# A change to a kernel

A Trainium2 kernel in raw Bass. Each change is traced through the code before it is run; then its result is given, and at the end why.

## The inputs

From the reference program:

~~~python
D_MODEL = 1024
BATCH = 1
SEQ = 512
DEPTH = 2
GLA_HEADS = 4
GLA_DK = 64
GLA_DV = 128
GLA_GATE_RANK = 16
GLA_GATE_TEMP = 16.0
GLA_CHUNK = 64
NSA_HEADS = 8
NSA_KV_GROUPS = 2
NSA_HPG = NSA_HEADS // NSA_KV_GROUPS
NSA_DH = 64
NSA_CMP_BLOCK = 32
NSA_CMP_STRIDE = 16
NSA_CMP_HIDDEN = 128
NSA_SEL_BLOCK = 64
NSA_TOPN = 16
NSA_WINDOW = 512
NSA_QBLOCK = 128
NSA_BRANCHES = 3
SGU_WIDTH = 2 * D_MODEL
SGU_GROUPS = 8
SGU_CHUNK = 128
FFN_HIDDEN = 4 * D_MODEL
NORM_EPS = 1e-6
NEG_BIG = -1e30
POS_BIG = 1e30
EVEN_PROJ_SIZES = (GLA_HEADS * GLA_DK, GLA_HEADS * GLA_DK, GLA_HEADS * GLA_DV, GLA_GATE_RANK, GLA_HEADS * GLA_DV, NSA_HEADS * NSA_DH, NSA_KV_GROUPS * NSA_DH, NSA_KV_GROUPS * NSA_DH, NSA_KV_GROUPS * NSA_DH, NSA_KV_GROUPS * NSA_DH, NSA_KV_GROUPS * NSA_DH, NSA_KV_GROUPS * NSA_DH, NSA_HEADS * NSA_BRANCHES)
EVEN_PROJ_WIDTH = sum(EVEN_PROJ_SIZES)
EVEN_MIX_WIDTH = GLA_HEADS * GLA_DV + NSA_HEADS * NSA_DH
DEPTH_2 = 1
HEAD_DIM = 64
N_HEADS_B = 4
def setup_inputs(seed=0):
    out = dict(first_inputs(seed))
    for name, value in second_inputs(seed + 1).items():
        if name != "x":
            out[name + "_2"] = value
    return out
def setup_inputs(seed=0):
    import zlib
    import numpy as np
    out = dict(_drawn_inputs(seed))
    spreads = {}
    factors = {'nsa_gate_b': 4.701,
     'o_ln_g': 3.8,
     'o_ln_b': 8.0,
     'b_ada_2': 6.216,
     'norm_mix_2': 8.0,
     'norm_ffn_2': 8.0,
     'norm_final_2': 2.781}
    for name, (base, spread) in spreads.items():
        noise = np.random.default_rng([zlib.crc32(name.encode()), seed]).standard_normal(out[name].shape)
        drawn = base * np.exp(spread * noise) if base else spread * noise
        out[name] = jnp.asarray(drawn.astype(out[name].dtype))
    for name, factor in factors.items():
        out[name] = (out[name] * factor).astype(out[name].dtype)
    return out
~~~

## The kernel

This version passes the check below. Parts that the changes do not touch are left out, as marked.

~~~python
from contextlib import ExitStack
import numpy as np
import concourse.bass as bass
from concourse import mybir
F32 = mybir.dt.float32
F32R = mybir.dt.float32r
I32 = mybir.dt.int32
ALU = mybir.AluOpType
ACT = mybir.ActivationFunctionType
AX = mybir.AxisListType
P = 128
SEQ, D = 512, 1024
NT = SEQ // P
DK = D // P
# ... lines 15 to 17 left out
HD = 64
# ... lines 19 to 33 left out
        self.engine, self.semaphore, self.n = engine, semaphore, 0
    def link(self, instruction):
        instruction.then_inc(self.semaphore, 1)
        self.n = self.n + 1
        self.engine.wait_ge(self.semaphore, self.n)
# ... lines 39 to 45 left out
        self.first, self.count, self.unit, self.done, self.per = first, count, unit, done, per
E_IN = ("small", "gq", "gk", "gv0", "kc", "gv1", "nq0", "nq1", "ks_kw", "vs_vw", "gr0", "gr1")
def plan():
    order = [("e_in", len(E_IN), 2), ("e_out", 4, 0),
# ... lines 50 to 54 left out
             ("s_qk", 6, 2), ("s_va", 3, 2), ("s_small", 1, 1), ("s_qkb", 2, 2), ("s_vb", 1, 2),
# ... lines 56 to 64 left out
def program(nc, A, out):
    S, N_TILES, N_UNITS = plan()
# ... lines 67 to 81 left out
    with ctx:
        def sb(name, shape, dt=F32):
            return ctx.enter_context(nc.sbuf_tensor(name, shape, dt))
        KB_ = 256
        h = sb("h", [P, NT, D])
        w_raw = sb("w_raw", [P, 2, TILE])
        w_hi = sb("w_hi", [P, 2, TILE], F32R)
        w_lo = sb("w_lo", [P, 2, TILE], F32R)
        g1_row = sb("g1_row", [P, D])
        g2_row = sb("g2_row", [P, D])
        ident = sb("ident", [P, P])
        ones = sb("ones", [P, P])
        causal = sb("causal", [P, P])
        cols = sb("cols", [P, 174])
        col_bias = sb("col_bias", [P, 2, DK])
        col_mod = sb("col_mod", [P, 4, DK])
        small = sb("small", [P, 64])
        ss = sb("ss", [P, 16])
        rstd = sb("rstd", [P, 16])
        neg_half = sb("neg_half", [P, 1])
        att_stat = sb("att_stat", [P, 2, 16])
        chunk_decay = sb("chunk_decay", [P, 2, 8])
        branch_gate = sb("branch_gate", [P, NT, NG_COLS])
        col_gain = cols[:, 0:48].rearrange("p (g k) -> p g k", g=6)
        c_col = cols[:, 48:56]
        b_ada_col = cols[:, 56:104]
        ln_g_col = cols[:, 104:120]
        ln_b_col = cols[:, 120:136]
        b_gate = cols[:, 136:138]
# ... lines 111 to 116 stand in the diff
            stack = ExitStack()
            if at_kb:
                arena[0] += 1
                stack.enter_context(nc.sbuf_tensor(f"pad{arena[0]}", [P, int(at_kb * KB_)], F32))
            t = stack.enter_context(nc.sbuf_tensor(name, shape, dt))
            stack.close()
            return t
        W_, M_, R_, E_, X_, Y_ = 0, 4, 20, 24, 34, 66
        work = place("work", [P, 2, SEQ], W_)
        const_rows = place("const_rows", [P, 2, P], W_)
# ... lines 127 to 140 left out
        v_sw = place("v_sw", [P, NT, 4, HD], Y_ + 52)
# ... lines 142 to 148 left out
        cmp_x = place("cmp_x", [P, 2, 8, 2, CMP_N], W_)
        v_cmp = place("v_cmp", [P, NT, 2, HD], W_)
        gn_sum = place("gn_sum", [P, SEQ], W_ + 2)
# ... lines 152 to 161 left out
        cmp_w2 = place("cmp_w2", [P, 2, HD], R_ + 1.5)
# ... lines 163 to 183 left out
        gate_t = place("gate_t", [P, 2 * DK, SEQ], Y_)
        bias_near = place("bias_near", [P, SLOTS, 256], Y_ + 24)
        bias_far = place("bias_far", [P, 2, SLOTS, 224], Y_ + 28)
        q_kb = place("q_kb", [P, 4, SEQ], Y_ + 36)
        f_tmp = place("f_tmp", [P, SEQ], Y_ + 44)
# ... lines 189 to 194 stand in the diff
        yt_lo = place("yt_lo", [P, 4, SEQ], Y_ + 56, F32R)
        mg_hi = place("mg_hi", [P, DK, SEQ], X_, F32R)
        mg_lo = place("mg_lo", [P, DK, SEQ], X_ + 16, F32R)
        col_no = place("col_no", [P, 260], Y_ + 48, I32)
# ... lines 199 to 202 left out
        ps = ctx.enter_context(nc.psum_tensor("ps", [P, 8, 512], F32))
# ... lines 204 to 234 left out
        f_made, f_sum, up_ready = sem("f_made"), sem("f_sum"), sem("up_ready")
        a_scored, a_maxed, a_exped, a_turned, a_copied, a_valued, a_normed, a_rowed, a_taken = (sem(x) for x in (
            "a_scored", "a_maxed", "a_exped", "a_turned", "a_copied", "a_valued", "a_normed", "a_rowed", "a_taken"))
        mg_ready, upa_gated = sem("mg_ready"), sem("upa_gated")
        far_turned, far_ready = sem("far_turned"), sem("far_ready")
# ... lines 240 to 279 left out
        DENSE_E = 2 * E_IN.index("gr0")
# ... lines 281 to 290 left out
        S_UNITS = [(dil_, it, t, half) for dil_ in (True, False) for it in range(2) for t in range(NT) for half in range(2)]
        N_S = len(S_UNITS)
        class Filler:
            def __init__(self):
                self.units = []
                for name, kind in (("s_small", "small"), ("s_qkb", "turned"), ("s_vb", "straight"), ("s_gate", "turned"),
# ... lines 297 to 302 left out
                self.first = S["s_small"].unit
                before, after = DK, (4, 4)
                n = len(self.steps) - before - sum(after)
                self.bounds = [0, before] + [before + n * (u + 1) // N_S for u in range(N_S)]
# ... lines 307 to 331 left out
        def _(sp):
# ... lines 333 to 411 left out
            n = S["s_small"].first
# ... lines 413 to 430 left out
        def _(pool):
            chain = Chain(pool, pool_chain)
            nc.gpsimd.memset(ident[:, :], 0.0).then_inc(pool_chain, 1)
# ... lines 434 to 440 left out
            chain.link(nc.gpsimd.affine_select(out=ident[:, :], in_=ident[:, :], compare_op=ALU.not_equal, fill=1.0,
# ... lines 442 to 444 left out
            nc.gpsimd.memset(ones[:, :], 1.0).then_inc(consts_made, 1)
            n_squares = [0]
            def rstds(count):
                for _ in range(count):
# ... lines 449 to 452 left out
                    chain.link(nc.gpsimd.tensor_scalar(ss[:, c:c + 1], ss[:, c:c + 1], EPS, None, ALU.add))
# ... lines 454 to 465 left out
            nc.gpsimd.tensor_tensor(w_lo[:, 1, :], w_raw[:, 1, :], w_hi[:, 1, :].bitcast(F32),
                                    ALU.subtract).then_inc(w_lo_ready, 1)
# ... lines 468 to 475 left out
            for hd in range(GLA_HEADS):
                pool.wait_ge(bank_free, 4 + DENSE_E + hd + 1)
                pool.wait_ge(gn_done, hd + 1)
                nc.gpsimd.tensor_tensor(o_gla[:, hd, :], o_gla[:, hd, :], e_t[:, 4 + hd, :], ALU.mult).then_inc(gla_value, 1)
# ... lines 480 to 494 left out
            def ada_use(cc, k):
# ... lines 496 to 502 left out
                add = nc.gpsimd.tensor_tensor(ada_acc[:, cc % 2, :], ada_acc[:, cc % 2, :], ada_w[:, s, :], ALU.add)
# ... lines 504 to 524 left out
            nc.gpsimd.iota(col_no[:, 0:256], pattern=[[1, 256]], base=0, channel_multiplier=0).then_inc(f_made, 1)
            nc.gpsimd.iota(col_no[:, 256:257], pattern=[[0, 1]], base=0, channel_multiplier=1).then_inc(f_made, 1)
            for f in range(DK):
                pool.wait_ge(bank_free, 4 + S["s_upb"].unit + f + 1)
                nc.gpsimd.tensor_tensor(gate_of(f), gate_of(f), gate_of(DK + f),
                                        ALU.add).then_inc(y_value, 1)
# ... lines 531 to 533 left out
        def _(act):
# ... lines 535 to 725 left out
            def in_between(x):
# ... lines 727 to 752 left out
                if x == 16:
                    act.wait_ge(gla_oe, 8)
                    for hd in range(GLA_HEADS):
                        o = nc.scalar.activation(gn_square[:, hd, :], o_gla[:, hd, :], ACT.Square)
# ... lines 757 to 790 left out
            def gla_high(hd):
                act.wait_ge(gla_value, hd + 1)
                nc.scalar.activation(gla_hi[:, hd, :], o_gla[:, hd, :], ACT.Copy).then_inc(gla_hi_ready, 1)
# ... lines 794 to 898 left out
            for i in range(6):
                if i:
                    split_next(st, i, 0, i // 2)
                for f in range(2):
# ... lines 903 to 911 left out
                    nc.scalar.activation(dst, src, ACT.Copy, scale=HD ** -0.5 if u < 6 else 1.0).then_inc(bank_free, 1)
# ... lines 913 to 921 left out
            def keep_far(x):
                st = S["s_va"]
                act.wait_ge(mm_done, st.done + 2 + x + 1)
                if x >= 2:
                    act.wait_ge(far_turned, x - 1)
# ... lines 927 to 929 left out
            def take_far(x):
                act.wait_ge(far_turned, x + 1)
                nc.scalar.activation(v_ab[:, :, 256 + P * x:256 + P * (x + 1)],
                                     ps[:, 4 + x, :].rearrange("p (r c) -> p r c", r=4), ACT.Copy).then_inc(far_ready, 1)
# ... lines 934 to 937 left out
            take_far(0)
            keep_far(2)
            take_far(1)
            keep_far(3)
            def exp_scores(u):
                s = u % 2
                dil_, it, t, half = S_UNITS[u]
                a, b = (256 - P * min(2, t + 1), SEQ) if dil_ else (0, P * (t + 1))
                st_ = att_stat[:, s, 8 * (u // 2 % 2):8 * (u // 2 % 2) + 8]
                act.wait_ge(a_maxed, u + 1)
                if u >= 2:
                    act.wait_ge(a_turned, u - 1)
                nc.scalar.activation(s_prob[:, s, a:b], ps[:, s, a:b], ACT.Exp, scale=-1.0, bias=st_[:, 1:2],
                                     accum_out=st_[:, 2:3]).then_inc(a_exped, 1)
# ... lines 952 to 959 left out
            def take_filled(j):
# ... lines 961 to 963 left out
                if kind == "small":
                    fa = f_row[0:4, :]
                    nc.scalar.activation(fa, src[0:4, :], ACT.Identity, bias=b_forget[:, 0:1])
# ... lines 967 to 970 left out
                elif name == "s_qkb":
                    nc.scalar.activation(q_kb[:, 2 * i + f, :], src, ACT.Copy,
                                         scale=HD ** -0.5 if i == 0 else 1.0).then_inc(bank_free, 1)
                elif kind == "straight":
                    nc.scalar.activation(v_ab[:, 2 * f:2 * f + 2, 768:1024], src.rearrange("p (t c) -> p t c", t=2),
                                         ACT.Copy).then_inc(bank_free, 1)
                elif name == "s_gate":
                    nc.scalar.activation(gate_of(2 * i + f), src, ACT.Tanh, scale=0.5).then_inc(bank_free, 1)
# ... lines 979 to 991 stand in the diff
                copy_turned(u)
                if u + 2 < N_S:
                    exp_scores(u + 2)
            for phase in range(N_S, N_S + 3):
# ... lines 996 to 1031 left out
        def _(dve):
            chain = Chain(dve, dve_chain)
            def split_lo(n, slot):
                dve.wait_ge(w_hi_ready, n + 1)
                nc.vector.tensor_tensor(w_lo[:, slot, :], w_raw[:, slot, :], w_hi[:, slot, :].bitcast(F32),
                                        ALU.subtract).then_inc(w_lo_ready, 1)
            def split_next(st, i, q):
                if isinstance(i, int) and st.first + i + 1 >= N_TILES:
                    return
                split_lo(i + (st.first + 1), (st.first + q + 1) % 2)
# ... lines 1042 to 1051 left out
            def first_lo():
                for k in range(DK):
                    dve.wait_ge(x_hi_ready, k + 1)
                    nc.vector.scalar_tensor_tensor(x_lo[:, k, :], ps[:, k, :], col_gain[:, 0, k:k + 1],
                                                   x_hi[:, k, :].bitcast(F32), ALU.mult, ALU.subtract).then_inc(x_ready, 1)
            def turned_lo(p, a):
                for k in range(DK):
                    hi, dst = x_hi[:, k, 256 * a:256 * a + 256], x_lo[:, k, 256 * a:256 * a + 256]
                    dve.wait_ge(x_hi_ready, x_base(p, a) + k + 1)
                    if p >= 4:
                        o = nc.vector.tensor_tensor(dst, work[:, k % 2, 0:256], hi.bitcast(F32), ALU.subtract)
                    else:
                        o = nc.vector.scalar_tensor_tensor(dst, turned_piece(p, a, k), col_gain[:, p, k:k + 1],
                                                           hi.bitcast(F32), ALU.mult, ALU.subtract)
                    o.then_inc(x_ready, 1)
            def split_counted(n):
                dve.wait_ge(w_lo_ready, n)
                split_lo(n, n % 2)
# ... lines 1070 to 1073 left out
            def post(pass_no, e, partial, row_no, p):
                n = S[HEADS[p]].first
                dve.wait_ge(rows_loaded, 16 * row_no)
                for a in range(2):
# ... lines 1078 to 1080 left out
                    for t in (2 * a, 2 * a + 1):
# ... lines 1082 to 1086 left out
                        nc.vector.scalar_tensor_tensor(h[:, t, :], m[:, t, :], rstd[:, c:c + 1], h[:, t, :],
                                                       ALU.mult, ALU.add).then_inc(h_ready, 1)
# ... lines 1089 to 1095 left out
            def add_sum(pass_no, t):
                dve.wait_ge(mm_done, sum_done(pass_no, t))
                nc.vector.tensor_tensor(m[:, t, :], m[:, t, :], bank_pair(t), ALU.add).then_inc(m_added, 1)
# ... lines 1099 to 1105 left out
            split_lo(0, 0)
            first_lo()
            def gate_sums():
                dve.wait_ge(e_masks, 1)
                for b_ in range(2):
                    dve.wait_ge(gla_pre, b_ + 1)
                    chain.link(nc.vector.tensor_scalar(cum[:, b_, :], cum[:, b_, :], 0.0, None, ALU.min))
                    chain.link(nc.vector.tensor_tensor(cum[:, b_, :], cum[:, b_, :], t1[:, b_, :], ALU.subtract))
                    chain.link(nc.vector.tensor_scalar(cum[:, b_, :], cum[:, b_, :], 1.0 / 16.0, None, ALU.mult))
                    chain.link(nc.vector.tensor_tensor_scan(cum[:, b_, :], keep[:, :], cum[:, b_, :], 0.0,
                                                            ALU.mult, ALU.add))
                    c3 = cum[:, b_, :].rearrange("p (n c) -> p n c", c=CH)
                    nc.vector.tensor_tensor(k_end[:, b_, :].rearrange("p (n c) -> p n c", c=CH),
                                            c3[:, :, CH - 1:CH].broadcast_to([P, 8, CH]), c3,
                                            ALU.subtract).then_inc(gla_log, 1)
# ... lines 1121 to 1127 left out
            def cmp_blocks(step):
# ... lines 1129 to 1131 left out
                for g in range(2):
                    src = x_c[:, 2 * x + g, :].rearrange("p (c s) -> p s c", s=CMP_STRIDE)
                    o = nc.vector.tensor_tensor(
                        cmp_x[:, step % 2, :, g, :], src[:, 0:CMP_STRIDE:2, part:part + CMP_N],
                        cmp_pos[:, x, 8 * part:8 * part + 8].unsqueeze(2).broadcast_to([P, 8, CMP_N]), ALU.add)
# ... lines 1137 to 1145 left out
            def next_states(v):
                b_, t = divmod(v, 4)
                dve.wait_ge(gla_ds, v + 1)
                for c in range(2 if t < 3 else 1):
                    n = 2 * t + c
                    chain.link(nc.vector.scalar_tensor_tensor(
                        state[:, b_, n + 1, :], state[:, b_, n, :], chunk_decay[:, b_, n:n + 1],
                        ps[:, 5 + c, 0:P], ALU.mult, ALU.add))
                dve.sem_inc(gla_s, 1)
            def cmp_max(w):
# ... lines 1156 to 1158 left out
                add = nc.vector.tensor_tensor(
                    part, ps[:, 7, :].rearrange("p (t h c) -> p h t c", h=4, t=NT),
                    cmp_add[:, :, :].unsqueeze(1).broadcast_to([P, 4, NT, 32]), ALU.add)
                chain.link(add)
                flat = part.rearrange("p h t c -> p (h t) c")
                chain.link(nc.vector.tensor_reduce(stat, flat, AX.X, ALU.max))
                nc.vector.tensor_tensor(flat, flat, stat.unsqueeze(2).broadcast_to([P, 16, 32]),
                                        ALU.subtract).then_inc(cmp_less, 1)
            def cmp_scale(w):
# ... lines 1168 to 1171 left out
                chain.link(nc.vector.tensor_tensor(part, part, cmp_one[:, :, :].unsqueeze(1).broadcast_to([P, 4, NT, 32]),
                                                   ALU.mult))
                chain.link(nc.vector.tensor_reduce(stat, flat, AX.X, ALU.add))
# ... lines 1175 to 1180 left out
                nc.vector.tensor_tensor(flat, flat, stat.unsqueeze(2).broadcast_to([P, 16, 32]),
                                        ALU.mult).then_inc(cmp_ready, 1)
            def gn_scale(hd):
                dve.wait_ge(gn_spread, hd + 1)
                nc.vector.scalar_tensor_tensor(o_gla[:, hd, :], o_gla[:, hd, :], gla_norm[:, hd:hd + 1], ps[:, 3 + hd, :],
                                               ALU.mult, ALU.mult).then_inc(gn_done, 1)
            def in_between(x):
                if x == 2:
                    gate_sums()
                if x == 3:
                    dve.wait_ge(e_loaded, 16 * 3)
                    dve.wait_ge(bank_free, 4 + 3)
                    nc.vector.tensor_tensor(branch_gate[:, :, :], branch_gate[:, :, :],
                                            gate_rows[:, :].unsqueeze(1).broadcast_to([P, NT, NG_COLS]),
                                            ALU.add).then_inc(gates_added, 1)
# ... lines 1196 to 1222 left out
                if x == 19:
                    for hd in range(GLA_HEADS):
                        gn_scale(hd)
            for x in range(DENSE_E):
                if x % 2 == 0 and x:
                    n = x // 2 + 1
                    split_lo(n, n % 2)
# ... lines 1230 to 1232 left out
            def n_max(u, z):
# ... lines 1234 to 1237 left out
                nc.vector.tensor_tensor_reduce(
                    out=scores, in0=scores, in1=n_causal[:, SEQ - nk:SEQ], scale=-1.0, scalar=3.0e38,
                    op0=ALU.add, op1=ALU.min, accum_out=n_stat(u)[:, z:z + 1]).then_inc(n_maxed, 1)
            def n_scale(u):
                it, t, half = N_UNITS_E[u]
                hd, nk, st_ = 2 * it + half, P * (t + 1), n_stat(u)
                dve.wait_ge(n_exped, 2 * u + 2)
                chain.link(nc.vector.reciprocal(st_[:, 4:6], st_[:, 2:4]))
                for z in range(2):
                    part = n_prob[:, u % 2, z, 0:nk]
                    nc.vector.tensor_scalar(part, part, st_[:, 4 + z:5 + z], branch_gate[:, t, 3 * hd + 1 + z:3 * hd + 2 + z],
                                            ALU.mult, ALU.mult).then_inc(n_scaled, 1)
            def n_take(pair):
# ... lines 1251 to 1255 left out
                nc.vector.tensor_tensor(lo, src, hi.bitcast(F32), ALU.subtract).then_inc(n_taken, 1)
            def gate_r(x):
                hd = x - DENSE_E
                if hd == 0:
                    dve.wait_ge(bank_free, 4 + DENSE_E)
                dve.wait_ge(r_tanh, hd + 1)
                nc.vector.scalar_tensor_tensor(e_t[:, 4 + hd, :], e_t[:, 4 + hd, :], 1.0, ps[:, 7, :],
                                               ALU.add, ALU.mult).then_inc(bank_free, 1)
            def gla_part(hd):
                dve.wait_ge(gla_hi_ready, hd + 1)
                nc.vector.tensor_tensor(gla_lo[:, hd, :], o_gla[:, hd, :], gla_hi[:, hd, :].bitcast(F32),
                                        ALU.subtract).then_inc(gla_ready, 1)
            def split_lo_part(n, part):
                dve.wait_ge(w_hi_ready, n + 1)
                c = slice(part * TILE // 2, (part + 1) * TILE // 2)
                o = nc.vector.tensor_tensor(w_lo[:, n % 2, c], w_raw[:, n % 2, c], w_hi[:, n % 2, c].bitcast(F32), ALU.subtract)
# ... lines 1272 to 1296 left out
            split_lo(len(E_IN) + 1, (len(E_IN) + 1) % 2)
# ... lines 1298 to 1302 left out
            def two_parts(hi, lo, src):
                chain.link(nc.vector.tensor_copy(hi, src))
                return nc.vector.tensor_tensor(lo, src, hi.bitcast(F32), ALU.subtract)
# ... lines 1306 to 1322 left out
            def ada_take(cc):
                dve.wait_ge(ada_mm, cc + 1)
                if cc in (2, 5):
                    row_ = g1_row if cc == 2 else g2_row
                    nc.vector.tensor_tensor(row_[:, :], row_[:, :], bank_pair(3), ALU.add).then_inc(ada_mod, 1)
                    return
                j = {0: 0, 1: 1, 3: 2, 4: 3}[cc]
                chain.link(nc.vector.tensor_tensor(col_mod[:, j, :], ps[:, 6, 0:DK], b_ada_col[:, DK * cc:DK * cc + DK],
                                                   ALU.add))
                if j % 2 == 0:
                    nc.vector.tensor_copy(col_bias[:, j // 2, :], col_mod[:, j, :]).then_inc(ada_mod, 1)
                else:
                    p = 4 + j // 2
                    nc.vector.scalar_tensor_tensor(col_gain[:, p, :], col_mod[:, j, :], 1.0, col_gain[:, p, :],
                                                   ALU.add, ALU.mult).then_inc(ada_mod, 1)
# ... lines 1338 to 1358 left out
            def y_part(f):
                dve.wait_ge(y_hi_ready, f + 1)
                nc.vector.tensor_tensor(y_lo[:, :, f * P:(f + 1) * P], work[:, f % 2, :].rearrange("p (n c) -> p n c", c=P),
                                        y_hi[:, f, :].bitcast(F32).rearrange("p (n c) -> p n c", c=P),
                                        ALU.subtract).then_inc(y_ready, 1)
            def gated(f):
# ... lines 1365 to 1367 left out
                chain.link(nc.vector.scalar_tensor_tensor(r, w_sum[:, f // 2, :], ln_b_col[:, f:f + 1],
                                                          b_s_row[:, f // 2, :], ALU.mult, ALU.add))
                dve.wait_ge(mix_mm, f + 1)
                w4 = work[:, f % 2, :].rearrange("p (n c) -> p n c", c=P)
                nc.vector.scalar_tensor_tensor(w4, ps[:, 4 + f % 4, :].rearrange("p (n c) -> p n c", c=P),
                                               ln_g_col[:, f:f + 1], r.unsqueeze(1).broadcast_to([P, NT, P]),
                                               ALU.mult, ALU.add).then_inc(mix_evac, 1)
# ... lines 1375 to 1382 left out
            for i in range(st.count):
                split_next(st, i, i)
                if i == 0:
# ... lines 1386 to 1388 left out
                    for t in range(NT):
                        dve.wait_ge(ln_rstd, t + 1)
                        nc.vector.tensor_scalar(v_ln[:, t, :], v_ln[:, t, :], mv[:, t, 0:1], mv[:, t, 1:2],
                                                ALU.subtract, ALU.mult).then_inc(ln_done, 1)
# ... lines 1393 to 1403 left out
            dve.wait_ge(f_made, 2)
# ... lines 1405 to 1408 left out
            chain.link(nc.vector.tensor_scalar(near_0, part_i, 4.0, part_r, ALU.mult, ALU.add))
            chain.link(nc.vector.tensor_scalar(near_0, near_0, float(P), None, ALU.add))
            chain.link(nc.vector.tensor_scalar(far_0, part_i, 96.0, None, ALU.add))
            for which, base in ((0, near_0), (1, far_0)):
                chain.link(nc.vector.tensor_scalar(dist[:, which, :], col_f[:, 0:256], -1.0, base, ALU.mult, ALU.add))
                chain.link(nc.vector.tensor_scalar(bad[:, which, :], dist[:, which, :], 0.0, NEG, ALU.is_lt, ALU.mult))
            chain.link(nc.vector.tensor_scalar(bad[:, 2, :], dist[:, 0, :], float(DILATED[0][0]), NEG, ALU.is_gt, ALU.mult))
            chain.link(nc.vector.tensor_tensor(bad[:, 0, :], bad[:, 0, :], bad[:, 2, :], ALU.add))
# ... lines 1417 to 1420 left out
            chain.link(nc.vector.tensor_tensor(bad[:, 2, :], bad[:, 2, :], bad[:, 1, :], ALU.add))
            for slot in range(SLOTS):
                nc.vector.scalar_tensor_tensor(bias_near[:, slot, :], dist[:, 0, :], -ALIBI[slot],
                                               bad[:, 0, :], ALU.mult, ALU.add)
                for g in range(2):
                    nc.vector.scalar_tensor_tensor(bias_far[:, g, slot, :], dist[:, 1, 0:224],
                                                   -4.0 * ALIBI[(g + 1) * SLOTS + slot],
                                                   bad[:, 1 + g, 0:224], ALU.mult, ALU.add)
            nc.vector.memset(causal_row[:, 0:SEQ - P], 0.0)
            chain.link(nc.vector.tensor_copy(causal_row[:, SEQ - P:SEQ], causal[:, :]))
            for i in range(2, 6):
# ... lines 1432 to 1439 stand in the diff
                s = u % 2
                dil_, it, t, half = S_UNITS[u]
                st_ = stat(u)
                dve.wait_ge(a_scored, u + 1)
                if not dil_:
                    n = P * (t + 1)
                    nc.vector.tensor_tensor_reduce(
                        out=ps[:, s, 0:n], in0=ps[:, s, 0:n], in1=causal_row[:, SEQ - n:SEQ], scale=-1.0,
                        scalar=3.0e38, op0=ALU.add, op1=ALU.min, accum_out=st_[:, 1:2]).then_inc(a_maxed, 1)
# ... lines 1449 to 1451 left out
                chain.link(nc.vector.tensor_tensor_reduce(
                    out=near, in0=near, in1=bias_near[:, slot, 256 - n0:256], scale=-1.0,
                    scalar=3.0e38, op0=ALU.add, op1=ALU.min, accum_out=st_[:, 0:1]))
                far = ps[:, s, 256:512].rearrange("p (g c) -> p g c", g=2)
                nc.vector.tensor_tensor_reduce(
                    out=far, in0=far, in1=bias_far[:, :, slot, 96 - 32 * t:224 - 32 * t], scale=-1.0,
                    scalar=st_[:, 0:1], op0=ALU.add, op1=ALU.min, accum_out=st_[:, 1:2]).then_inc(a_maxed, 1)
            def norm_rows(u):
# ... lines 1460 to 1464 left out
                nc.vector.tensor_scalar(o_rows[:, pair % 2, half * HD:(half + 1) * HD], ps[:, 4 + half, 0:HD],
                                        st_[:, 3:4], 0.5, ALU.mult, ALU.mult).then_inc(a_normed, 1)
            def take_pair(pair):
# ... lines 1468 to 1474 left out
                chain.link(nc.vector.tensor_copy(hi, src))
                nc.vector.tensor_tensor(lo, src, hi.bitcast(F32), ALU.subtract).then_inc(a_taken, 1)
            def forget_sum():
                dve.wait_ge(f_sum, 1)
# ... lines 1479 to 1486 stand in the diff
                        split_lo(filler.tile(j) + 2, filler.tile(j) % 2)
            def take_up(phase):
                for j in filler.finished(phase):
                    name, kind, i, f = filler.units[j]
                    if name == "s_upa":
                        dve.wait_ge(mm_done, filler.done(j))
                        nc.vector.scalar_tensor_tensor(gate_of(f), gate_of(f), 1.0, ps[:, 6 + j % 2, :],
# ... lines 1494 to 1499 stand in the diff
                if u % 2 == 0 and u >= 2:
                    take_pair(u // 2 - 1)
                take_up(u + 1)
                norm_rows(u)
                if u == 3:
                    forget_sum()
                split_filled(u)
            split_filled(N_S)
# ... lines 1508 to 1516 stand in the diff
                nc.vector.tensor_tensor(mg_lo[:, f, :], gate_of(f), mg_hi[:, f, :].bitcast(F32),
                                        ALU.subtract).then_inc(mg_ready, 1)
            for f in range(DK):
# ... lines 1520 to 1529 stand in the diff
                for t in (2 * a, 2 * a + 1):
                    dve.wait_ge(mm_done, sum_done(8, t))
                    chain.link(nc.vector.tensor_tensor(m[:, t, :], bank_pair(t), g1_row[:, :], ALU.mult))
                    nc.vector.tensor_tensor(h[:, t, :], h[:, t, :], m[:, t, :], ALU.add).then_inc(h_ready, 1)
# ... lines 1534 to 1567 left out
            for t in range(NT):
                split_next(S["g_down1"], t, t)
                chain.link(nc.vector.tensor_tensor(m[:, t, :], m[:, t, :], g2_row[:, :], ALU.mult))
                chain.link(nc.vector.tensor_tensor(h[:, t, :], h[:, t, :], m[:, t, :], ALU.add))
            dve.wait_ge(rows_loaded, 16 * 5)
            for a in range(2):
                for t in (2 * a, 2 * a + 1):
                    dve.wait_ge(mm_done, sum_done(10, t))
                    chain.link(nc.vector.tensor_tensor(m[:, t, :], bank_pair(t), g2_row[:, :], ALU.mult))
                    nc.vector.tensor_tensor(h[:, t, :], h[:, t, :], m[:, t, :], ALU.add).then_inc(h_ready, 1)
# ... lines 1578 to 1583 left out
        def _(pe):
# ... lines 1585 to 1588 left out
            def first_transposes():
                for t in range(NT):
                    pe.wait_ge(xs_ready, t + 1)
                    for k in range(DK):
                        o = nc.tensor.transpose(ps[:, k, t * P:(t + 1) * P], m[:, t, k * P:(k + 1) * P], ident[:, :])
                        if t == NT - 1:
                            o.then_inc(xt_done, 1)
            def transposed(p, t):
                pe.wait_ge(xs_ready, 4 * p + t + 1)
                for k in range(DK):
                    c = (t % 2) * P
                    o = nc.tensor.transpose(turned_piece(p, t // 2, k)[:, c:c + P], m[:, t, k * P:(k + 1) * P], ident[:, :])
# ... lines 1601 to 1733 left out
            for which, count in ((0, 120), (1, 54)):
                nc.tensor.transpose(ps[:, which, 0:count], const_rows[0:count, which, :],
                                    ident[0:count, 0:count]).then_inc(consts_turned, 1)
            pe.wait_ge(consts_taken, 2)
            first_transposes()
            def dense(x, middle):
# ... lines 1740 to 1745 left out
                if name == "small" and f == 1:
                    pe.wait_ge(bank_free, 4 + 1)
                    for t in range(NT):
                        o = nc.tensor.transpose(ps[:, bank_, t * 32:(t + 1) * 32], f_row[96:128, t * P:(t + 1) * P],
                                                ident[96:128, 96:128])
# ... lines 1751 to 1768 left out
            def gate_scores():
                pe.wait_ge(e_loaded, 16 * 3)
                pe.wait_ge(bank_free, 4 + 1)
                for b_ in range(2):
                    nc.tensor.matmul(ps[:, 6 + b_, :], w_gate[HD:HD + RANK, b_ * P:(b_ + 1) * P], f_row[HD:HD + RANK, :],
# ... lines 1774 to 1785 left out
            def cmp_keys():
                pe.wait_ge(cmp_act, 1)
                for g in range(2):
                    for half in range(2):
                        nc.tensor.matmul(ps[half * HD:(half + 1) * HD, 7, 128 + 32 * g:160 + 32 * g], cmp_w2[:, 0, :],
                                         cmp_hid[:, g, :], start=True, stop=True)
                for t in range(NT):
                    for g in range(2):
                        o = nc.tensor.matmul(ps[32 * t:32 * t + 32, 7, 192 + HD * g:192 + HD * (g + 1)], cmp_hid[:, 2 + g, :],
# ... lines 1795 to 1820 left out
            def scores_gla(v):
# ... lines 1822 to 1831 left out
                nc.tensor.transpose(ps[:, 3, P:2 * P], k_end[:, b_, toks], ident[:, :]).then_inc(gla_a, 1)
            def ds_gla(v):
# ... lines 1834 to 1841 left out
                for c in range(2):
                    r = slice(c * CH, (c + 1) * CH)
                    for j in range(2):
                        hd = 2 * b_ + j
                        o = nc.tensor.matmul(ps[j * HD:(j + 1) * HD, 5 + c, 0:P],
                                             k_end_t[r, v % 2, j * HD:(j + 1) * HD], g_v[r, t, hd * P:(hd + 1) * P],
                                             start=True, stop=True)
                o.then_inc(gla_ds, 1)
            def o_gla_of(v):
# ... lines 1851 to 1856 left out
                for j in range(2):
                    hd = 2 * b_ + j
                    nc.tensor.matmul(ps[:, 3 + j, 3 * P:4 * P], g_v[:, t, hd * P:(hd + 1) * P], am[:, v % 2, j, :],
                                     start=True, stop=False)
                for c in range(2):
                    for j in range(2):
                        r = slice(j * HD, (j + 1) * HD)
# ... lines 1864 to 1866 left out
            def gn_sums():
                pe.wait_ge(gn_sq, 1)
                pe.wait_ge(gla_ket, 8)
                for hd in range(GLA_HEADS):
                    o = nc.tensor.matmul(ps[32 * hd:32 * hd + 32, 4, :], ones[:, 0:32], gn_square[:, hd, :], start=True, stop=True)
                o.then_inc(gn_mm, 1)
            def gn_spreads():
                pe.wait_ge(gn_rs, 1)
                for hd in range(GLA_HEADS):
                    nc.tensor.matmul(ps[:, 3 + hd, :], ident[:, 32 * hd:32 * hd + 1].broadcast_to([P, P]), gn_sum[:, :],
# ... lines 1877 to 1906 left out
            def n_scores(u):
                it, t, half = N_UNITS_E[u]
                hd, g, nk, toks = 2 * it + half, it // 2, P * (t + 1), slice(t * P, (t + 1) * P)
# ... lines 1910 to 1913 left out
                for z in range(2):
                    r = slice(z * HD, (z + 1) * HD)
                    nc.tensor.matmul(ps[:, 2 * (u % 2) + z, 0:nk], nq_t[r, hd, toks], k_sw[r, g, 0:nk],
                                     start=True, stop=True).then_inc(n_scored, 1)
            def n_turn(u, z):
# ... lines 1919 to 1924 left out
                for i in range(t + 1):
                    o = nc.tensor.transpose(ps[:, 4 + 2 * z, i * P:(i + 1) * P], n_prob[:, u % 2, z, i * P:(i + 1) * P], ident[:, :])
                o.then_inc(n_turned, 1)
            def n_values(part):
# ... lines 1929 to 1934 left out
                for i in range(t + 1):
                    for half in range(2):
                        o = nc.tensor.matmul(ps[half * HD:(half + 1) * HD, 5, 0:P], v_sw[:, i, 2 * z + g, :],
                                             n_prob_t[(2 * pair + half) % 3][:, z, i * P:(i + 1) * P],
                                             start=(z == 0 and i == 0), stop=False)
                for half in range(2 * z):
                    o = nc.tensor.matmul(ps[half * HD:(half + 1) * HD, 5, 0:P], v_cmp[:, t, g, :], cmp_pt[:, 2 * it + half, :],
# ... lines 1942 to 1994 left out
            def ada(cc):
                pe.wait_ge(ada_sum, cc + 1)
                if cc in (2, 5):
                    for half in range(2):
                        o = nc.tensor.matmul(ps[:, 6 + half, :], ones[:, :], ada_acc[:, cc % 2, half * 512:(half + 1) * 512],
                                             start=True, stop=True)
                else:
                    for k in range(DK):
                        o = nc.tensor.matmul(ps[:, 6, k:k + 1], ada_acc[:, cc % 2, k * P:(k + 1) * P], ones[:, 0:1],
# ... lines 2004 to 2043 left out
            for i in range(1, st.count):
                straight_tile(st, i, i)
                if i == 1:
                    pe.wait_ge(x_ready, x_base(3, 0))
                    pe.wait_ge(s_masks, 1)
                    for g in range(8):
                        o = nc.tensor.transpose(ps[:, 4 + g // 4, (g % 4) * P:(g % 4 + 1) * P], w_s[:, g, :], ident[:, :])
                        if g % 4 == 3:
                            o.then_inc(ws_mm, 1)
                if i == 3:
                    for half in range(2):
                        pe.wait_ge(ws_copied, half + 1)
                        nc.tensor.matmul(ps[:, 6 + half, :], ones[:, :],
# ... lines 2057 to 2080 left out
            def far_turn(x):
                pe.wait_ge(bank_free, 4 + S["s_va"].unit + 2 + x + 1)
                for c in range(4):
                    o = nc.tensor.transpose(ps[:, 4 + x, c * P:(c + 1) * P], s_prob[:, x % 2, c * P:(c + 1) * P], ident[:, :])
                o.then_inc(far_turned, 1)
# ... lines 2086 to 2092 left out
            def s_scores(u):
                s = u % 2
                dil_, it, t, half = S_UNITS[u]
                r, toks = slice(half * HD, (half + 1) * HD), slice(t * P, (t + 1) * P)
                if u >= 2:
                    pe.wait_ge(a_exped, u - 1)
                if u == 16:
                    pe.wait_ge(f_made, 3)
# ... lines 2101 to 2107 stand in the diff
                nc.tensor.matmul(ps[:, s, 256 - n0:256], q_k[r, it, toks],
                                 q_k[r, 6 + it, P * (t + 1) - n0:P * (t + 1)], start=True, stop=True)
                for g in (1, 2):
                    for c in range(4):
                        o = nc.tensor.matmul(ps[32 * c:32 * c + 32, s, 128 * g + 128:128 * g + 256],
# ... lines 2113 to 2115 left out
            def s_turn(u):
# ... lines 2117 to 2123 left out
                for i in range(n):
                    o = nc.tensor.transpose(ps[:, 2 + s, i * P:(i + 1) * P],
                                            s_prob[:, s, first + i * P:first + (i + 1) * P], ident[:, :])
                o.then_inc(a_turned, 1)
            def s_values(u):
                s, pair = u % 2, u // 2
                dil_, it, t, half = S_UNITS[u]
                v = it * P + half * HD
# ... lines 2132 to 2136 left out
                if not dil_:
                    for i in range(t + 1):
                        o = nc.tensor.matmul(ps[:, 4 + half, 0:HD], s_prob_t[:, s, i * P:(i + 1) * P],
                                             v_ab[:, i, 768 + v:768 + v + HD], start=(i == 0), stop=(i == t))
# ... lines 2141 to 2143 left out
                for i in range(n0):
                    nc.tensor.matmul(ps[:, 4 + half, 0:HD], s_prob_t[:, s, i * P:(i + 1) * P],
                                     v_ab[:, t + 1 - n0 + i, v:v + HD], start=(i == 0), stop=False)
                for g in (1, 2):
                    for c in range(4):
                        lhs = s_prob_t[:, s, (n0 + g - 1) * P + 32 * c:(n0 + g - 1) * P + 32 * c + 32]
                        o = nc.tensor.matmul(ps[32 * c:32 * c + 32, 4 + half, 0:HD], lhs,
                                             v_ab[:, c, 256 * g + v:256 * g + v + HD], start=False, stop=(g == 2))
                o.then_inc(a_valued, 1)
            def s_rows(pair):
# ... lines 2154 to 2156 left out
                nc.tensor.transpose(ps[:, 5, P:2 * P], o_rows[:, pair % 2, :], ident[:, :]).then_inc(a_rowed, 1)
            def fill(j, k):
# ... lines 2159 to 2161 left out
                if k == 0:
                    pe.wait_ge(w_lo_ready, n + 1)
                    if kind == "up" and f >= 2:
                        pe.wait_ge(upa_gated, f - 1)
# ... lines 2166 to 2168 left out
                if kind == "up":
                    if f == 0 and k == 0:
                        pe.wait_ge(a_taken, N_S // 4)
# ... lines 2172 to 2182 left out
                            k == 0, k == DK - 1)
                if k == filler.depth(j) - 1:
                    o.then_inc(mm_done, 1)
            pe.wait_ge(bank_free, 4 + S["s_va"].unit + 4)
            s_scores(0)
# ... lines 2188 to 2196 stand in the diff
                    s_scores(u + 2)
                if u % 2 == 0 and u >= 2:
                    s_rows(u // 2 - 1)
                for j, k in filler.during(u + 1):
                    fill(j, k)
                s_values(u)
            for j, k in filler.during(N_S + 1):
                fill(j, k)
            s_rows(N_S // 2 - 1)
            for j, k in filler.during(N_S + 2):
                fill(j, k)
            pe.wait_ge(a_taken, N_S // 2)
# ... lines 2209 to 2248 left out
~~~

## The check

Each version is built for the chip and then run in the instruction-level simulator with its race detector on. The run must end, and the outputs must be finite and agree with the reference within bounds. A version can fail by a data race, a semaphore race, a deadlock, NaN or inf, wrong values, a read of memory that it has not written, or a refusal by the build. The simulator fills memory that was never written with NaN and refuses most reads of bytes that still belong to an earlier tile.

## Change 1, to the kernel above

~~~diff
--- before.py
+++ after.py
@@ -111,6 +111,7 @@
         gla_norm = cols[:, 138:142]
         cmp_pos = cols[:, 142:174].rearrange("p (x a) -> p x a", x=2)
         b_forget = sb("b_forget", [4, 1])
+        f_pick = sb("f_pick", [P, 4], F32R)
         f_row = sb("f_row", [P, SEQ])
         arena = [0]
         def place(name, shape, at_kb, dt=F32):
@@ -189,6 +190,7 @@
         o_rows = place("o_rows", [P, 2, P], Y_ + 46)
         v_ab = place("v_ab", [P, NT, 1024], M_)
         causal_row = place("causal_row", [P, SEQ], W_)
+        f_two = place("f_two", [P, SEQ], W_ + 2, F32R)
         s_prob = place("s_prob", [P, 2, SEQ], E_)
         s_prob_t = place("s_prob_t", [P, 2, SEQ], R_)
         yt_hi = place("yt_hi", [P, 4, SEQ], Y_ + 48, F32R)
@@ -979,13 +981,13 @@
                 if filler.closes(j):
                     n = filler.tile(j) + 2
                     split_hi(n, n % 2, loaded(n), filler.done(j))
+            take_far(2)
+            take_far(3)
+            exp_scores(0)
+            act.wait_ge(far_turned, 4)
+            exp_scores(1)
             n = S["s_small"].first + 1
             split_hi(n, n % 2, loaded(n), S["s_va"].done + 6)
-            take_far(2)
-            exp_scores(0)
-            take_far(3)
-            act.wait_ge(far_turned, 4)
-            exp_scores(1)
             for u in range(N_S):
                 for j in filler.finished(u):
                     take_filled(j)
@@ -1432,8 +1434,6 @@
                 split_next(S["s_qk"], i, i % 2)
             for i in range(3):
                 split_next(S["s_va"], i, i % 2)
-            n = S["s_small"].first + 1
-            split_lo(n, n % 2)
             def stat(u):
                 return att_stat[:, u % 2, 8 * (u // 2 % 2):8 * (u // 2 % 2) + 8]
             def max_scores(u):
@@ -1479,8 +1479,12 @@
                 fa, fb = f_row[0:4, :], f_tmp[0:4, :]
                 chain.link(nc.vector.tensor_scalar(fa, fa, 0.0, None, ALU.min))
                 chain.link(nc.vector.tensor_tensor(fb, fb, fa, ALU.subtract))
-                nc.vector.tensor_tensor_scan(fa, ones[0:4, 0:1].broadcast_to([4, SEQ]), fb, 0.0,
-                                             ALU.mult, ALU.add).then_inc(f_made, 1)
+                chain.link(nc.vector.tensor_tensor_scan(fa, ones[0:4, 0:1].broadcast_to([4, SEQ]), fb, 0.0,
+                                                        ALU.mult, ALU.add))
+                nc.vector.tensor_tensor(f_pick[0:HD, :], ident[0:HD, 0:4], ident[0:HD, 32:36], ALU.add)
+                chain.link(nc.vector.tensor_scalar(f_two[0:HD, :], causal_row[0:HD, :], 0.0, None, ALU.mult))
+                chain.link(nc.vector.tensor_copy(f_two[0:4, :], fa))
+                nc.vector.tensor_tensor(f_two[32:36, :], fa, f_two[0:4, :].bitcast(F32), ALU.subtract).then_inc(f_made, 1)
             def split_filled(phase):
                 for j in filler.finished(phase):
                     if filler.closes(j):
@@ -1494,6 +1498,8 @@
                                                        ALU.add, ALU.mult).then_inc(upa_gated, 1)
             max_scores(0)
             max_scores(1)
+            n = S["s_small"].first + 1
+            split_lo(n, n % 2)
             for u in range(N_S):
                 if u + 2 < N_S:
                     max_scores(u + 2)
@@ -1508,9 +1514,10 @@
             take_up(N_S + 1)
             take_pair(N_S // 2 - 1)
             take_up(N_S + 2)
-            split_filled(N_S + 2)
+            dve.wait_ge(upa_gated, DK)
             dve.wait_ge(bank_free, 4 + S["s_upa"].unit)
             dve.sem_inc(bank_free, DK)
+            split_filled(N_S + 2)
             st = S["s_upb"]
             def mg_part(f):
                 dve.wait_ge(y_hi_ready, 16 + f + 1)
@@ -1520,10 +1527,10 @@
                 dve.wait_ge(mm_done, st.done + f + 1)
                 nc.vector.scalar_tensor_tensor(gate_of(DK + f), gate_of(DK + f), 1.0,
                                                ps[:, (st.unit + f) % 4, :], ALU.add, ALU.mult).then_inc(bank_free, 1)
-                if f >= 2:
+                if f in (2, 3):
                     mg_part(f - 2)
-            mg_part(DK - 2)
-            mg_part(DK - 1)
+            for f in range(2, DK):
+                mg_part(f)
             splits_halved("s_out")
             n = S["g_up0"].first
             for a in range(2):
@@ -2101,7 +2108,7 @@
                 if not dil_:
                     n, hd = P * (t + 1), 2 * it + half
                     nc.tensor.matmul(ps[:, s, 0:n], q_kb[r, it, toks], q_kb[r, 2 + it, 0:n], start=True, stop=False)
-                    nc.tensor.matmul(ps[:, s, 0:n], ident[0:4, hd:hd + 1].broadcast_to([4, P]), f_row[0:4, 0:n],
+                    nc.tensor.matmul(ps[:, s, 0:n], f_pick[0:HD, hd:hd + 1].broadcast_to([HD, P]), f_two[0:HD, 0:n],
                                      start=False, stop=True).then_inc(a_scored, 1)
                     return
                 n0 = P * min(2, t + 1)
@@ -2188,9 +2195,10 @@
             far_turn(3)
             pe.wait_ge(bank_free, 4 + S["s_small"].unit)
             s_scores(1)
-            pe.wait_ge(far_ready, 4)
+            pe.wait_ge(far_ready, 3)
             for j, k in filler.during(0):
                 fill(j, k)
+            pe.wait_ge(far_ready, 4)
             for u in range(N_S):
                 s_turn(u)
                 if u + 2 < N_S:
~~~

### Trace

1. Hunks in order.
- Hunk 1: new persistent `f_pick` [P,4] F32R, 16 bytes per partition.
- Hunk 2: new `f_two` [P,512] F32R at W_+2, 2 KiB.
- Hunk 3 (ACT): `take_far(2)`, `take_far(3)`, `exp_scores(0)`, the `far_turned` 4 wait, `exp_scores(1)`, and only then `split_hi` of tile s_small.first+1.
- Hunk 4 (DVE): removes `split_lo` of that tile before the score maxima.
- Hunk 5 (DVE): the scan is linked; `f_pick` and `f_two` are built; `f_made` moves to the last write.
- Hunk 6 (DVE): that `split_lo` now follows `max_scores(1)`.
- Hunk 7: new wait `upa_gated` >= DK; `split_filled(N_S + 2)` follows the `sem_inc`.
- Hunk 8: `mg_part` 0 and 1 stay in the loop; 2 to 7 follow it.
- Hunk 9 (PE): the forget matmul has K=64, F32R.
- Hunk 10 (PE): `far_ready` 3 before filling, 4 after.

2. Space. Persistent tiles, taking TILE=2048 (8 slices of 256 columns) and NG_COLS at most 32: h 16384, three w tiles 49152, g rows 8192, ident/ones/causal 1536, cols 696, col_bias and col_mod 192, small/ss/rstd/neg_half 388, att_stat and chunk_decay 192, branch_gate 512, b_forget 4, f_row 2048. That is 79296, with `f_pick` 79312. The highest printed arena end is `yt_lo`, Y_+56+8 = 130 KiB = 133120. The sum is 212432, against about 208 KiB. About 400 bytes remain, and rounding small tiles to 32 bytes costs under 100. A higher hidden placement cannot be excluded, but `f_two` lies inside the arena and adds nothing to its height.

3. Does `f_two` overlap live data? `causal_row` is W_..W_+2 and `f_two` is W_+2..W_+4; M_ starts at 4. Its aliases are `work[:,1,:]` and `gn_sum`. `y_part` and `gated` use `work` on DVE before this phase. The next printed use of `work` is `turned_lo` for p = 5, which needs h updated after s_out, hence after all scores. Placements in lines 127 to 140, 142 to 148, 152 to 161, 163 to 183 and 199 to 202 are left out. No printed access conflicts.

4. Values. `f_pick[k,hd]` is ident[k,hd]+ident[k,32+hd]: one at k=hd and k=32+hd, zero elsewhere in 0..63. `f_two[0:64]` is `causal_row`*0.0. That row is zeros plus `causal`, written on all partitions by the memset and the linked copy; with finite mask entries the result is ±0. Rows 0:4 become rounded fa, rows 32:36 become fa minus that. The product is hi+lo of row hd, times 1.0. This represents the former ident pick more finely than a single reduced-precision part, and no unwritten row of 0..63 is read.

5. Ordering inside `forget_sum`. The scan is linked before the copy reads `fa`; the zeroing is linked before rows 0:4 are overwritten; the copy is linked before the subtract reads it. The subtract's SBUF inputs `f_row[0:4]` and `f_two[0:4]` both start in quadrant 0, and so do both ident slices, so the two-input quadrant hang in the Trainium skill's VectorE page does not arise. The output at partition 32 is a quadrant start. The unlinked `f_pick` add precedes three later DVE instructions; the PSUM page calls VectorE's queue strict FIFO, and the linked zeroing after it is waited on before the last write increments `f_made`.

6. Consumer. PE waits `f_made` >= 3 at u=16. S_UNITS has 2*2*4*2=32 entries and the first non-dilated one is u=16. The increments are two iotas and one DVE write, total 3. DVE's own `f_made` 2 wait stands before its increment, so only the iotas can meet it. `forget_sum` runs at u=3, so no cycle forms at 16.

7. Matmul legality. Both operands are F32R, both written by instructions whose output is F32R, both on partitions 0:64, n = 128 to 512, output one bank. Can half=1 collide? The q_kb matmul reads rows 64:128, then the forget matmul reads rows 0:64 into the same bank. The TensorE page says matmuls complete in program order, yet the PSUM page says two row tiles of one tiling mode writing one bank and quadrant can raise a collision. Before, the second was a K=4 matmul at row 0, also another row tile, but of smaller height. This is the most exposed new access; whether the detector models it is not shown. For half=0 both use rows 0:64 and there is nothing to ask. Accumulation flags are unchanged: start=True first, stop on the second.

8. ACT reorder. Could it wait in a circle? `take_far(2)` and `(3)` need far_turned 3 and 4. `far_turn(3)` needs bank_free for `keep_far(3)`, issued earlier on ACT. PE reaches `far_turn(3)` after `s_scores(0)`, which needs no new split. `exp_scores(0)` needs `a_maxed` 1, `exp_scores(1)` needs 2; DVE now issues both maxima before `split_lo`. `s_scores(1)` precedes filling. Then `split_hi` of first+1 runs and `split_lo` gets w_hi_ready. Had only ACT moved, DVE would have blocked; hunks 4 and 6 close that.

9. Does phase 0 filling need the moved tile? `bounds` gives phase 0 eight steps, exactly unit 0 of s_small. Its w_lo comes from `split_next(S["s_va"], 2)`, i.e. tile s_va.first+3 = s_small.first. The moved tile is s_qkb's first, needed from phase 1. Order of w_hi and w_lo increments is kept: first, first+1, then first+2 from the filler.

10. `far_ready` 3. Filler unit j uses bank 6+j%2 in the printed `take_up`; j=0 is bank 6. `take_far(2)` reads bank 4+2=6, and far_ready 3 means it is complete. Bank 7 waits until `far_ready` 4, which stands before any later fill and before `s_values` reads `v_ab`. `s_prob` slots: slot 0 is rewritten after far_turned 3, slot 1 after 4. The bank choice in `fill` itself is in lines left out.

11. `upa_gated`. `take_up` runs for phases 1 to 34 and increments once per s_upa unit, f=0..7, total DK. All eight instructions are already issued, so the wait is reachable. It makes the sequencer's `sem_inc` follow their completion. The `bank_free` wait depends on ACT's earlier evacuations, none of which needs the final `split_lo`. PE's upb start does not need that final `split_lo`, which DVE issues next and which is for the tile after s_upb's.

12. `mg_part`. Loop trips f=0..7 free upb banks; trips 2 and 3 run parts 0 and 1; then 2..7. Each waits y_hi_ready 16+f+1, fed by Pool's `y_value` after bank_free for f. Part order stays 0..7, so `mg_ready` keeps its meaning. Later parts delay only the s_out consumers; `mg_lo` is written later than before, never earlier.

13. Weighing. No printed line yields a certain fault. The reorders move together on ACT, DVE and PE, and far_ready 3 covers exactly bank 6. The riskiest new access is the F32R K=64 matmul over `f_two`: its bytes are ordered by `pe.wait_ge(f_made, 3)`, while the row-tile question for half=1, tight space and hidden aliases of W_+2 leave residual risk. The forecast is a pass.

Verdict before the run: it passes the check (chance of passing: 76 in 100).

### Result

The version failed with a data race.

~~~text
PsumBankConflict: PSUM bank conflict (core 0): PE WRITE(ps) and the earlier PE WRITE(ps) both use PSUM bank 1, partitions 0-31, and nothing orders them: the earlier instruction is PE instruction #7892 and engine PE is only synchronized with PE instructions through #7856. PSUM collision: two Tensor Engine matmuls from different row tiles (stationary operands at SBUF partitions 64 and 0, tiling mode 64x128) write the same PSUM bank quadrant (partitions 0-127 and 0-127) without ordering. The PE array runs different row tiles of one tiling mode concurrently; on trn2 this is NRT error 1004 (PSUM_COLLISION) at 4 or more fp32 columns per matmul and silently wrong sums at 1-2 columns.
Prior Instruction I-15132 :  PE Matmult wait:S[a_exped]>=16 out=[dt.float32@ps_set+512:[[4096, 128], [1, 128]]] in=[dt.float32@q_kb_set+132096:[[2048, 64], [1, 128]], dt.float32@q_kb_set+131072:[[2048, 64], [1, 128]]] start_tensor_calc=True stop_tensor_calc=False tile_size=(64, 128) tile_position=(64, 0) 
Current Instruction I-15133 :  PE Matmult out=[dt.float32@ps_set+512:[[4096, 128], [1, 128]]] in=[dt.float32r@f_two_set:[[512, 64], [1, 128]], dt.float32r@f_pick_set+1:[[4, 64], [0, 128]]] start_tensor_calc=False stop_tensor_calc=True tile_size=(64, 128) tile_position=(0, 0)  update:S[a_scored]++1
~~~

## Trying a fix

Step 7 found this pair: I-15132 runs at `tile_position=(64, 0)` from `q_kb`, I-15133 at `(0, 0)` from `f_two` and `f_pick`, both into PSUM bank 1. Hunk 9's `0:HD` sets it off; the operands need copies on `HD:P`, selected by `r`.

~~~diff
--- before.py
+++ after.py
@@ -1482,8 +1482,11 @@
                 chain.link(nc.vector.tensor_tensor_scan(fa, ones[0:4, 0:1].broadcast_to([4, SEQ]), fb, 0.0,
                                                         ALU.mult, ALU.add))
-                nc.vector.tensor_tensor(f_pick[0:HD, :], ident[0:HD, 0:4], ident[0:HD, 32:36], ALU.add)
-                chain.link(nc.vector.tensor_scalar(f_two[0:HD, :], causal_row[0:HD, :], 0.0, None, ALU.mult))
+                chain.link(nc.vector.tensor_tensor(f_pick[0:HD, :], ident[0:HD, 0:4], ident[0:HD, 32:36], ALU.add))
+                chain.link(nc.vector.tensor_tensor(f_pick[HD:P, :], ident[HD:P, 64:68], ident[HD:P, 96:100], ALU.add))
+                chain.link(nc.vector.tensor_scalar(f_two[:, :], causal_row[:, :], 0.0, None, ALU.mult))
                 chain.link(nc.vector.tensor_copy(f_two[0:4, :], fa))
-                nc.vector.tensor_tensor(f_two[32:36, :], fa, f_two[0:4, :].bitcast(F32), ALU.subtract).then_inc(f_made, 1)
+                chain.link(nc.vector.tensor_copy(f_two[64:68, :], fa))
+                chain.link(nc.vector.tensor_tensor(f_two[32:36, :], fa, f_two[0:4, :].bitcast(F32), ALU.subtract))
+                nc.vector.tensor_tensor(f_two[96:100, :], fa, f_two[0:4, :].bitcast(F32), ALU.subtract).then_inc(f_made, 1)
             def split_filled(phase):
                 for j in filler.finished(phase):
@@ -2109,5 +2112,5 @@
                     n, hd = P * (t + 1), 2 * it + half
                     nc.tensor.matmul(ps[:, s, 0:n], q_kb[r, it, toks], q_kb[r, 2 + it, 0:n], start=True, stop=False)
-                    nc.tensor.matmul(ps[:, s, 0:n], f_pick[0:HD, hd:hd + 1].broadcast_to([HD, P]), f_two[0:HD, 0:n],
+                    nc.tensor.matmul(ps[:, s, 0:n], f_pick[r, hd:hd + 1].broadcast_to([HD, P]), f_two[r, 0:n],
                                      start=False, stop=True).then_inc(a_scored, 1)
                     return
~~~

With `r`, both matmuls of each unit share one row tile, so queue order suffices. Partitions 64+hd and 96+hd carry the same high and low parts as hd and 32+hd, and every row read is written. `f_made` still reaches 3 and no space is added. The left-out aliases of W_+2 on the upper partitions and any fault after unit 17 remain risks; a pass is likely. Chance of passing: 83 in 100.

The patched version passed the check.

The run confirms that the reported pair is gone and that the values hold. The patched version was not run on a chip. The patch cures the fault: for half = 1 both matmuls read partitions 64 to 127. "both matmuls of each unit" holds for the 16 non-dilated units; a dilated one issues others. It gives up no part of the change, but adds three DVE instructions and likely unneeded `chain.link` waits on the `f_pick` adds.

## Why change 1 failed

Two row tiles of one tiling mode may not write one PSUM bank and quadrant unordered; the skill page on PSUM quotes the vendor's tiling guide on row tiles and the bank, and adds the mode and the quadrant from a measurement. Hunk 9 made the forget matmul a 64-row tile at partition 0, beside the `q_kb` matmul's 64-row tile at partition 64 for half = 1. Before the change the forget matmul had K = 4, likely a 32-row tile and so another mode than the 64-row one. A chip would be harmed: that page reports error 1004 at 4 or more fp32 columns. This kernel on a chip: not run.

The trace in hindsight. Step 7 raised the right question and cited the row-tile rule, then left it open with "whether the detector models it is not shown". It also set the old K=4 matmul beside the new one ("also another row tile, but of smaller height") without asking whether its height put it in another tiling mode. The rule speaks of "one tiling mode": K = 64 at row 64 followed by K = 64 at row 0 is that case, and K = 64 followed by K = 4 is not shown to be. Completion in program order was set against the rule, although the PSUM page measures the collision between such writes.

Step 13 carried the question as a residual risk and still forecast a pass. Its "No printed line yields a certain fault" is false: the `q_kb` line with `r` and hunk 9's line with `0:HD` are printed, and they are the reported pair. Step 2 summed with assumed TILE and NG_COLS; the build evidently had space. Step 3's list of aliases left out `cmp_x`, which starts at `W_` and takes 128 bytes times `CMP_N` per partition, so it reaches past `W_ + 2` if `CMP_N` is above 16; its printed use comes in the earlier compression phase, so this is not the fault. Step 3 found no printed conflict over `f_two`'s bytes, and the patched version, which writes them on all 128 partitions, passed.

To carry over. When a change alters the contraction rows of a matmul, work out its row tile, and that of each other matmul that writes the same PSUM bank, from start partition and height: two different row tiles of one tiling mode (here 64x128) writing one PSUM bank quadrant need an order between them, and issue order on PE is not one.
